# A change to a kernel

A Trainium2 kernel in raw Bass. Each change is traced through the code before it is run; then its result is given, and at the end why.

## The inputs

From the reference program:

~~~python
D_MODEL = 1024
BATCH = 1
SEQ = 512
DEPTH = 1
MEM_LEN = 256
HEAD_DIM = 64
ATTN_WIDTH = D_MODEL // 2
N_Q_HEADS = ATTN_WIDTH // HEAD_DIM
N_KV_HEADS = N_Q_HEADS // 4
Q_PER_KV = N_Q_HEADS // N_KV_HEADS
WINDOW = 128
BLOCK = 128
CONV_CH = D_MODEL // 4
CONV_WIDTH = 31
MEM_WIDTH = D_MODEL // 4
N_MEM_HEADS = MEM_WIDTH // HEAD_DIM
MIX_WIDTH = ATTN_WIDTH + CONV_CH + MEM_WIDTH
ROPE_THETA = 500000.0
ROPE_DIM = HEAD_DIM // 4
D_FF = 256 * math.ceil(8 * D_MODEL / 3 / 256)
EPS = 1e-6
Q_COLS = N_Q_HEADS * HEAD_DIM
KV_COLS = N_KV_HEADS * HEAD_DIM
GLU_COLS = 2 * CONV_CH
MQ_COLS = N_MEM_HEADS * HEAD_DIM
IN_COLS = Q_COLS + 2 * KV_COLS + GLU_COLS + MQ_COLS
SPLITS = [Q_COLS, Q_COLS + KV_COLS, Q_COLS + 2 * KV_COLS, Q_COLS + 2 * KV_COLS + GLU_COLS]
DEPTH_2 = 2
N_MIXERS = 2
N_HEADS = 16
N_KV_HEADS_2 = 4
GROUP = N_HEADS // N_KV_HEADS_2
IDX_HEADS = 8
IDX_DIM = 64
TOPK_MAX = 256
Q_BLOCK = 128
ROPE_THETA_2 = 10000.0
CONV_WIDTH_2 = 3
NORM_EPS = 1e-6
def setup_inputs(seed=0):
    out = dict(first_inputs(seed))
    for name, value in second_inputs(seed + 1).items():
        if name != "x":
            out[name + "_2"] = value
    return out
def setup_inputs(seed=0):
    import zlib
    import numpy as np
    out = dict(_drawn_inputs(seed))
    spreads = {}
    factors = {'g_q': 7.972,
     'g_k': 7.877,
     'sinks': 64.0,
     'b_dw': 3.859,
     'g_conv_ln': 2.918,
     'b_conv_ln': 8.0,
     'g_mem': 8.0,
     'g_mq': 8.0,
     'g_mk': 8.0,
     'norm1_g_2': 4.602,
     'norm2_g_2': 7.299,
     'attn_q_norm_g_2': 8.0,
     'attn_k_norm_g_2': 8.0,
     'idx_k_ln_g_2': 8.0,
     'idx_k_ln_b_2': 8.0}
    for name, (base, spread) in spreads.items():
        noise = np.random.default_rng([zlib.crc32(name.encode()), seed]).standard_normal(out[name].shape)
        drawn = base * np.exp(spread * noise) if base else spread * noise
        out[name] = __import__('jax').numpy.asarray(drawn.astype(out[name].dtype))
    for name, factor in factors.items():
        out[name] = (out[name] * factor).astype(out[name].dtype)
    return out
~~~

## The kernel

This version passes the check below. Parts that the changes do not touch are left out, as marked.

~~~python
from contextlib import ExitStack
import math
import numpy as np
import concourse.bass as bass
from concourse import mybir
ALU = mybir.AluOpType
ACT = mybir.ActivationFunctionType
F32 = mybir.dt.float32
F32R = mybir.dt.float32r
BF16 = mybir.dt.bfloat16
I32 = mybir.dt.int32
AX_X = mybir.AxisListType.X
P = 128
T = 512
D = 1024
KC = D // P
FF = 2816
FC = FF // P
M = 256
TT = T // P
MT = M // P
HD = 64
HV = HD + 1
RING = 4
LEAD = 3
WT = KC * P
# ... lines 27 to 29 left out
ADA = 512
ADA_STEPS = 2 * 6 * D // ADA
ADA_PER_FFN = 8
CONV_A = 31
CONV_B = 3
PAD_A = CONV_A - 1
# ... lines 36 to 42 left out
WI_SCALE = 8 ** -0.5 * HD ** -0.5
# ... lines 44 to 62 left out
        self.sem, self.keys, self.given = sem, list(keys), 0
        self.value = {k: n + 1 for n, k in enumerate(self.keys)}
        assert len(self.value) == len(self.keys)
    def at(self, key):
        assert self.keys[self.given] == key, (key, self.keys[self.given])
        self.given += 1
        return self.sem
def build(nc, A, out):
    ctx = ExitStack()
    with ctx:
        def sem(name):
            return ctx.enter_context(nc.semaphore(name))
# ... lines 75 to 83 left out
        ssum = keep("ssum", T)
        ada_raw = keep("ada_raw", 2 * 2 * ADA)
        ada_sum = keep("ada_sum", ADA)
        ones = keep("ones", P)
# ... lines 88 to 92 left out
        tiny = keep("tiny", 2)
# ... lines 94 to 96 left out
        sink8 = keep("sink8", 8)
# ... lines 98 to 101 left out
        wi = keep("wi", TT * 8)
# ... lines 103 to 128 left out
        def bank(n):
            return ps[:, n * T:(n + 1) * T]
        def chunk(t, k, width=T):
            return t[:, k * width:(k + 1) * width]
        def col(name, n=0, count=1):
            at = COLS[name][0] + n
            return cols[:, at:at + count]
        def f32(ap):
            return ap.bitcast(F32)
        oA_hi, oA_lo = ([chunk(o, k) for k in range(KC)] for o in (outA_hi, outA_lo))
        oB_hi, oB_lo = ([chunk(h, k) for k in range(KC)] for h in (h_hi, h_lo))
# ... lines 140 to 146 stand in the diff
        for stage, count in (("ffn0", UP_JOBS + DOWN_JOBS), ("mixA", len(TILES_A)), ("outA", KC),
                             ("ffn1", UP_JOBS + DOWN_JOBS), ("mixB", len(TILES_B)), ("outB", KC),
# ... lines 149 to 161 left out
        job_done = sem("job_done")
# ... lines 163 to 172 left out
        spread_done = sem("spread_done")
        raw_hi_done = sem("raw_hi_done")
# ... lines 175 to 180 stand in the diff
        normed = sem("normed")
        h_hi_done = sem("h_hi_done")
# ... lines 183 to 199 left out
        def has_norm(t):
            return t[:2] in ("kA", "qA", "mq", "mk", "kB", "qB", "ki")
        def has_rope(t):
            return t[:2] in ("kA", "qA", "kB", "qB", "ki", "qi")
        def is_token_major(t):
            return t[:2] in ("vA", "mv", "vB", "wi")
# ... lines 206 to 208 left out
        NORMS = [t for t in HEADS if has_norm(t) and not is_query(t)]
        SQUARES = [t for t in HEADS if has_norm(t)]
        SCALED = [t for t in HEADS if is_query(t) or t[:2] == "qi"]
        ROPES = [t for t in HEADS if has_rope(t)]
# ... lines 213 to 221 left out
        h_std = Marks(sem("h_std"), in_step_order(NORMS, 1.5))
        h_rstd = Marks(sem("h_rstd"), in_step_order(NORMS, 1.5))
        h_normed = Marks(sem("h_normed"), in_step_order(NORMS, 1.5))
        h_rot = Marks(sem("h_rot"), in_step_order(ROPES, 1.5))
        h_sin = Marks(sem("h_sin"), in_step_order(ROPES, 1.5))
        h_roped = Marks(sem("h_roped"), in_step_order(ROPES, 1.5))
        evac = Marks(sem("evac"), [t for t in TILES_A + TILES_B if is_token_major(t) or t == "ki" or t[0] == "g"])
# ... lines 229 to 236 left out
        def turn_bank(t):
            return bank(6) if t in TILES_A else tile_bank(t)
        def features_of(t):
            if t == "vA":
                return sig[:, :]
            if t[:2] == "mv":
                return sig[:, int(t[2]) * M:(int(t[2]) + 1) * M]
            return relu[0:8, 0:T] if t == "wi" else chunk(relu, int(t[2]))
        glu_done = Marks(sem("glu_done"), ["a0", "a1"])
        QUERIES = [t for t in TILES_A if is_query(t)], [t for t in TILES_B if is_query(t)]
        PAIRS = PAIRS_A + PAIRS_B
        HALVES = [pair + (half,) for pair in PAIRS for half in range(2)]
        GROUPS = [("a", n) for n in range(len(PAIRS_A) // 2)] + [("b", n) for n in range(len(PAIRS_B) // 2)]
        def keys_of(pair):
            return {"win": P if pair[2] == 0 else 2 * P, "mem": M, "dsa": (pair[2] + 1) * P}[pair[0]]
        def kept_by_dve(pair):
            return pair[0] == "dsa" and pair[2] == 3 and pair[1] % 2 == 1
# ... lines 254 to 279 left out
        u_pt_act = Marks(sem("u_pt_act"), [p for p in PAIRS if not kept_by_dve(p)])
        u_pt_dve = Marks(sem("u_pt_dve"), [p for p in PAIRS if kept_by_dve(p)])
# ... lines 282 to 292 left out
        IDX = [(b, h) for b in range(1, TT) for h in range(8)]
        i_score = Marks(sem("i_score"), IDX)
        i_relu = Marks(sem("i_relu"), IDX)
        i_sum = Marks(sem("i_sum"), IDX)
        TOPS = []
        for b in range(1, TT):
# ... lines 299 to 317 stand in the diff
        def query_column(pair):
            kind, j, b = pair
            return (j + 4 if kind == "mem" else j) * 2 * TT + b * 2
        def turned_and_kept(pair, pT, width):
            n, at = keys_of(pair), 2 * (PAIRS.index(pair) % 2) * width
# ... lines 323 to 327 left out
        def turned_of(t, qn):
            return chunk(qn, (h_rot.value[t] - 1) % 2)
        def after(eng, marks, key):
            eng.wait_ge(marks.sem, marks.value[key])
        def after_nth(eng, marks, n):
            if n >= 0:
                eng.wait_ge(marks.sem, n + 1)
        block = ctx.enter_context(nc.Block())
        @block.sync
        def _(sp):
            def load(first, i, step, src):
                slot, width = first % RING, src.shape[-1]
# ... lines 340 to 390 left out
        def _(pool):
            def ada_load(n, piece):
                pool.wait_ge(ada_sum_done, n * 8 + (2 * piece + 2))
                src = A["ada_w"][bass.ds(n, 1), :, piece * 2 * ADA:(piece + 1) * 2 * ADA]
                pool.dma_start(ada_raw[:, (piece % 2) * 2 * ADA:(piece % 2 + 1) * 2 * ADA],
                             src.rearrange("a p n -> (a p) n")).then_inc(ada_in[piece % 2], 16)
# ... lines 397 to 401 left out
            def split(first):
# ... lines 403 to 405 left out
                for half in range(2):
                    at = slot * WT + half * WT // 2
                    low = pool.tensor_tensor(w_lo[:, at:at + WT // 2], w_raw[:, at:at + WT // 2],
                                             f32(w_hi[:, at:at + WT // 2]), ALU.subtract)
                low.then_inc(w_lo_done, 1)
# ... lines 411 to 414 left out
            pool.dma_start(memx[:, :], A["mem"]).then_inc(stage_in, 16)
            pool.dma_start(matsA[:, :], A["mats"]).then_inc(stage_in, 16)
# ... lines 417 to 422 stand in the diff
            pool.wait_ge(x_done, 32)
            pool.dma_start(matsB[:, :], A["mats"]).then_inc(stage_in, 16)
            pool.dma_start(ropB[:, 0:T].bitcast(I32), A["positions_2"]).then_inc(stage_in, 16)
            for j in range(LEAD, len(TILES_B) + KC):
# ... lines 427 to 429 left out
        def _(pe):
            def product(ready, dest, pairs, first, last):
                for n, ((s_hi, s_lo), (m_hi, m_lo)) in enumerate(pairs):
# ... lines 433 to 436 left out
                    mm = pe.matmul(dest, s_lo, m_hi, start=False, stop=last and n == len(pairs) - 1)
# ... lines 438 to 445 left out
            def norm_total(n):
                pe.wait_ge(sq_done, KC * (n + 1))
                pe.wait_ge(ss_done, KC * (n + 1))
                for b in range(TT):
                    to = bank(6)[:, b:b + 1]
                    pe.matmul(to, ssum[:, b * P:(b + 1) * P], ones[:, 0:1], start=True, stop=False)
                    mm = pe.matmul(to, tmp[:, T + b * P:T + (b + 1) * P], ones[:, 0:1], start=False, stop=True)
# ... lines 453 to 556 left out
            def tile_job(tiles, stage, m, n_norm):
                t, js = tiles[m], first_job[stage] + m
                freed(tiles, m)
                take(js)
# ... lines 561 to 567 stand in the diff
                    mm = product(ready, dest, [(weights(js, k), moving(k)) for k in range(KC)], True, True)
                mm.then_inc(job_done, 1)
            def turn_tile(tiles, m):
                t = tiles[m]
                after(pe, evac, t)
                if tiles is TILES_A and t != "vA":
                    after(pe, v_done, "vA" if t == "mv0" else "mv0")
                source = features_of(t)
                rows, blocks = (8 if t == "wi" else P), (MT if t[:2] == "mv" else TT)
                for q in range(blocks):
                    mm = pe.transpose(turn_bank(t)[:, q * rows:(q + 1) * rows], source[:, q * P:(q + 1) * P],
                                      identity[0:rows, 0:rows])
                mm.then_inc(v_turned.at(t), 1)
            def head_sum(t, mats):
                after(pe, h_sq, t)
                n = h_sq.value[t] - 1
                hs = hsA if mats is matsA else hsB
# ... lines 585 to 590 stand in the diff
                        mm = pe.matmul(bank(4 if t[1] == "B" else 7)[:, at:at + 2],
                                       hs[:, (n % 2) * T + b * P:(n % 2) * T + (b + 1) * P], mats[:, P:2 * P:HD],
                                       start=True, stop=True)
# ... lines 594 to 601 stand in the diff
            def head_turn(t, mats, which, qn):
                after(pe, h_scaled if t in h_scaled.value else h_normed, t)
                n = h_rot.value[t] - 1
                after_nth(pe, h_sin, n - 1)
                at = MATS[which][0]
                pe.matmul(bank(5), mats[:, at:at + P], chunk(qn, n % 2), start=True, stop=True)\
                    .then_inc(h_rot.at(t), 1)
# ... lines 609 to 619 left out
            def pair_score(pair, q_of, k_of, ident, mask):
# ... lines 621 to 624 left out
                for half in range(2):
                    rows = slice(half * HD, (half + 1) * HD)
                    mm = pe.matmul(to[:, half, :], q_of(rows), k_of(rows), start=True, stop=mask is None)
                if mask is not None:
                    for half in range(2):
                        mm = pe.matmul(to[:, half, :], ident, mask, start=False, stop=True)
# ... lines 631 to 652 left out
            def pair_values(pair, pT, width, values_of):
# ... lines 654 to 659 left out
                for half in range(2):
# ... lines 661 to 663 left out
                    for c, v in enumerate(vs):
                        mm = pe.matmul(bank(6)[:, slot * HV:(slot + 1) * HV], pT[:, at + c * P:at + (c + 1) * P], v,
                                       start=c == 0, stop=c == len(vs) - 1)
                if X % 2 == 1:
                    mm.then_inc(o_out.at(group), 1)
            def group_turn(group):
# ... lines 670 to 674 left out
                for c in range(2):
                    at = (2 * (G % 2) + c) * P
                    mm = pe.transpose(bank(7)[:, c * P:(c + 1) * P], osb[:, at:at + P], mats[:, 0:P])
                mm.then_inc(o_turned.at(group), 1)
            pe.wait_ge(job_done, RING)
            idle(24)
            pe.wait_ge(prep, 1)
            ffn(0)
# ... lines 683 to 700 stand in the diff
                mm.then_inc(p_misc.at(what), 1)
            def sumsA(u):
# ... lines 703 to 729 left out
            after(pe, d_misc, "qnsA")
            attention(PAIRS_A, scoreA, lambda pair: pair_turn(pair, pA, M, matsA), valuesA, sumsA)
            project("outA", 2, g_lo.sem, g_lo.value[("a", 11)], oA_hi, oA_lo)
# ... lines 733 to 739 stand in the diff
                    turn_tile(TILES_B, m - 1)
                if m == 1:
                    after(pe, evac, "ki")
                    pe.matmul(bank(6), matsB[:, P:2 * P], kraw[:, :], start=True, stop=True)\
                        .then_inc(p_misc.at("ki_total"), 1)
                if m == 2:
# ... lines 746 to 764 stand in the diff
                if b and j == 0:
                    after(pe, top, (b, "mask"))
                at = starts[b] if b else 0
                pair_score(pair, lambda rows: qB[rows, j * T + b * P:j * T + (b + 1) * P],
# ... lines 769 to 778 left out
            project("outB", 4, g_lo.sem, g_lo.value[GROUPS[-1]], oB_hi, oB_lo)
# ... lines 780 to 792 left out
        def _(act):
# ... lines 794 to 890 left out
            def head_scale(t, js, gain, dest):
                if has_norm(t):
                    after(act, h_sq, t)
                else:
                    act.wait_ge(job_done, js + 1 + RING)
                if has_rope(t):
                    after_nth(act, h_sin, h_rot.value[t] - 3)
                    after_nth(act, h_rot, h_rot.value[t] - 3)
                act.activation(dest, tile_bank(t), ACT.Copy, scale=gain).then_inc(h_scaled.at(t), 1)
            def keep_tile(t, m, dest, scale=1.0):
                after(act, v_turned, t)
                of = turn_bank(t)[:, 0:{"mv": M, "wi": TT * 8}.get(t[:2], T)]
                if t != "wi":
                    of = of.rearrange("p (h d) -> p h d", d=HD)
                act.activation(dest, of, ACT.Copy, scale=scale).then_inc(v_done.at(t), 1)
            def values_place(v, first, count):
                return v[:, first * HV:(first + count) * HV].rearrange("p (h d) -> p h d", d=HV)[:, :, 0:HD]
            def query_std(which, count):
                after(act, sq_read, QUERIES[which == "B"][-1])
                act.activation(qstd[:, 0:count], bank(4 if which == "B" else 7)[:, 0:count], ACT.Sqrt, bias=tiny[:, 0:1],
                               scale=1.0 / HD).then_inc(a_misc.at("std" + which), 1)
            def head_std(t, hr):
                n = h_sq.value[t] - 1
                after(act, sq_read, t)
                if h_std.value[t] > 1:
                    after(act, h_normed, h_std.keys[h_std.value[t] - 2])
                W = M if t[:2] == "mk" else T
                act.activation(hr[:, 0:W], bank(4)[:, 0:W], ACT.Sqrt, bias=tiny[:, 0:1], scale=1.0 / HD)\
                    .then_inc(h_std.at(t), 1)
            def exp_pair(pair, p, width, qsc):
# ... lines 921 to 924 left out
                for half in range(2):
                    at = (2 * (X % 2) + half) * width
                    act.activation(p[:, at:at + n], scores_of(pair, n)[:, half, :], ACT.Exp,
                                   bias=small2(1, pair)[:, half:half + 1], scale=qsc[:, q + half:q + half + 1])\
                        .then_inc(u_exp.at(pair + (half,)), 1)
            def keep_turned(pair, pT, width):
                X, n = PAIRS.index(pair), keys_of(pair)
                after(act, u_turned, pair)
                after_nth(act, o_out, X // 2 - 1)
                act.activation(*turned_and_kept(pair, pT, width), ACT.Copy).then_inc(u_pt_act.at(pair), 1)
# ... lines 935 to 937 left out
            def group_high(group):
                after(act, o_turned, group)
                to, of = group_places(False, group)
# ... lines 941 to 952 stand in the diff
            act.wait_ge(consts_in, 16)
            act.activation(c_act[:, :], col("c", 0, KC), ACT.Silu).then_inc(prep, 1)
            act.activation(sink8[:, :], col("sinks", 0, 8), ACT.Copy).then_inc(a_misc.at("sink8"), 1)
# ... lines 956 to 968 left out
            for m in range(len(TILES_A) + 2):
                if m < len(TILES_A):
                    t = TILES_A[m]
                    if m:
                        lead(J + m)
# ... lines 974 to 979 stand in the diff
                    if t[:2] in ("vA", "mv"):
                        act.wait_ge(job_done, J + m + 1 + RING)
                        if t == "vA":
                            after(act, glu_done, "a1")
                        else:
                            after(act, v_turned, "vA")
                        act.activation(features_of(t), tile_bank(t)[:, 0:T if t == "vA" else M], ACT.Copy)\
                            .then_inc(evac.at(t), 1)
                    elif t == "g0":
                        after(act, d_misc, "g0_scaled")
                        act.activation(sig[:, :], sig[:, :], ACT.Sigmoid).then_inc(evac.at(t), 1)
                    elif t == "g1":
# ... lines 992 to 999 stand in the diff
                               turned_of(t, qnA) if t[0] == "q" else chunk(mq, int(t[2])))
                if 1 <= m <= len(TILES_A) and is_token_major(TILES_A[m - 1]):
# ... lines 1002 to 1013 stand in the diff
            def conv_part(u):
                if u == 3:
                    for c in range(2):
                        after(act, d_misc, f"ctr{c}")
                        act.activation(chunk(hsA, c), chunk(conv, c), ACT.Square).then_inc(a_misc.at(f"conv_sq{c}"), 1)
                if u == 5:
                    after(act, p_misc, "conv_var")
                    act.activation(hrA[:, :], bank(5), ACT.Sqrt, bias=tiny[:, 0:1], scale=1.0 / (2 * P))\
                        .then_inc(a_misc.at("conv_std"), 1)
                if u == 12:
                    for c in range(2):
                        after(act, d_misc, f"conv_n{c}")
                        act.activation(chunk(conv, c), chunk(conv, c), ACT.Silu, bias=col("cln_b", c))\
                            .then_inc(a_misc.at(f"conv_y{c}"), 1)
# ... lines 1028 to 1030 left out
            act.wait_ge(job_done, J + len(TILES_A) + RING)
            attention(PAIRS_A, pA, M, pTA, qscA, conv_part)
            project("outA", 2, col("g_ffn2", 0, KC))
            ffn(1, none)
            norm(3, modc[:, 0:KC])
# ... lines 1036 to 1041 stand in the diff
                    if m == 1:
                        tables("tabB", ropB, sinB, cosB)
                    if t == "ki":
                        act.wait_ge(job_done, J + m + 1 + RING)
                        act.activation(kraw[:, :], tile_bank(t), ACT.Copy).then_inc(evac.at(t), 1)
                    elif t == "wi":
                        act.wait_ge(job_done, J + m + 1 + RING)
                        act.activation(features_of(t), tile_bank(t)[0:8, :], ACT.Copy).then_inc(evac.at(t), 1)
                    elif t[:2] == "vB":
                        act.wait_ge(job_done, J + m + 1 + RING)
                        if t == "vB0":
                            after(act, v_turned, "wi")
# ... lines 1054 to 1059 stand in the diff
                if m == 2:
# ... lines 1061 to 1082 stand in the diff
            ffn(2, modc[:, 3 * KC:4 * KC])
            norm(5, modc[:, 6 * KC:7 * KC])
# ... lines 1085 to 1099 left out
        def _(dve):
            def split(first, i=0, step=4):
                slot = first % RING
                dve.wait_ge(w_hi_done, i * step + (first + 1))
                dve.tensor_tensor(chunk(w_lo, slot, WT), chunk(w_raw, slot, WT), f32(chunk(w_hi, slot, WT)),
                                  ALU.subtract).then_inc(w_lo_done, 1)
# ... lines 1106 to 1256 left out
                dve.tensor_copy(two, one.bitcast(I32)).then_inc(did("pos"), 1)
# ... lines 1258 to 1274 left out
            def head_norm(t, js, gain, hr, dest, src=None, bias=None):
                W = M if t[:2] == "mk" else T
                after(dve, h_std, t)
                dve.reciprocal(hr[:, 0:W], hr[:, 0:W]).then_inc(h_rstd.at(t), 1)
                after(dve, h_rstd, t)
                if has_rope(t):
                    after_nth(dve, h_sin, h_rot.value[t] - 3)
                if bias is None:
                    dve.scalar_tensor_tensor(dest, tile_bank(t)[:, 0:W], gain, hr[:, 0:W], ALU.mult, ALU.mult)\
                        .then_inc(h_normed.at(t), 1)
                else:
                    dve.scalar_tensor_tensor(dest, src, gain, hr[:, 0:W], ALU.mult, ALU.mult)\
                        .then_inc(d_misc.at("ki_g"), 1)
                    after(dve, d_misc, "ki_g")
                    dve.tensor_scalar(dest, dest, bias, None, ALU.add).then_inc(h_normed.at(t), 1)
# ... lines 1290 to 1325 left out
            def keep_turned(pair, pT, width):
                X = PAIRS.index(pair)
                after(dve, u_turned, pair)
                after_nth(dve, o_out, X // 2 - 1)
                dve.tensor_copy(*turned_and_kept(pair, pT, width)).then_inc(u_pt_dve.at(pair), 1)
# ... lines 1331 to 1391 left out
            dve.tensor_tensor(sig[:, :], bank(0), ssum[:, :], ALU.mult).then_inc(d_misc.at("g0_scaled"), 1)
# ... lines 1393 to 1396 left out
            GAINS = {"kA": "g_k", "mk": "g_mk"}
            taps = [(t, c) for t in range(CONV_A) for c in range(2)]
            def conv_tap(t, c):
                src = glu[:, c * (PAD_A + T) + t:c * (PAD_A + T) + t + T]
                w = col("w_dw", c * CONV_A + t)
                if t == 0:
                    dve.tensor_scalar(bank(2 + c), src, w, col("b_dw", c), ALU.mult, ALU.add).then_inc(d_conv.at((t, c)), 1)
                else:
                    after(dve, d_conv, (t - 1, c))
                    dve.scalar_tensor_tensor(chunk(conv, c) if t == CONV_A - 1 else bank(2 + c), src, w, bank(2 + c),
                                             ALU.mult, ALU.add).then_inc(d_conv.at((t, c)), 1)
            for m in range(len(TILES_A) + 2):
                if m < len(TILES_A):
                    t = TILES_A[m]
                    if t == "a0":
                        a0 = glu[:, PAD_A:PAD_A + T]
                        dve.wait_ge(job_done, J + m + 1 + RING)
                        dve.tensor_tensor(a0, bank(1), ssum[:, :], ALU.mult).then_inc(d_misc.at("a0_scaled"), 1)
                        after(dve, evac, "g0")
                        after(dve, d_misc, "a0_scaled")
                        dve.tensor_tensor(a0, sig[:, :], a0, ALU.mult).then_inc(glu_done.at(t), 1)
                    if t == "a1":
                        c = int(t[1])
                        after(dve, evac, f"g{c}")
                        dve.wait_ge(job_done, J + m + 1 + RING)
# ... lines 1422 to 1460 stand in the diff
                if u == 2:
                    after(dve, p_misc, "conv_total")
                    for c in range(2):
                        dve.scalar_tensor_tensor(chunk(conv, c), bank(5), -1.0 / (2 * P), chunk(conv, c), ALU.mult,
                                                 ALU.add).then_inc(d_misc.at(f"ctr{c}"), 1)
                if u in (7, 8):
                    part = hrA[:, (u - 7) * T // 2:(u - 6) * T // 2]
                    after(dve, a_misc, "conv_std")
                    dve.reciprocal(part, part).then_inc(d_misc.at(f"conv_rstd{u - 7}"), 1)
                if u == 9:
                    after(dve, d_misc, "conv_rstd1")
                    for c in range(2):
                        dve.scalar_tensor_tensor(chunk(conv, c), chunk(conv, c), col("cln_g", c), hrA[:, :], ALU.mult,
                                                 ALU.mult).then_inc(d_misc.at(f"conv_n{c}"), 1)
# ... lines 1475 to 1505 left out
            def take_top(b, r):
                n = (b + 1) * P
                s = score[:, starts[b]:starts[b] + n]
                if r == 0:
                    after(dve, i_sum, (b, 7))
                    at = MATS["mask"][0] + P
                    dve.tensor_tensor(s[:, n - P:n], s[:, n - P:n], matsB[:, at:at + P], ALU.add)\
                        .then_inc(top.at((b, "tri")), 1)
                after(dve, top, (b, "tri") if r == 0 else (b, r - 1, "take"))
                dve.max(top8[:, :], s).then_inc(top.at((b, r, "max")), 1)
                after(dve, top, (b, r, "max"))
                dve.match_replace(s, top8[:, :], s, TAKEN).then_inc(top.at((b, r, "take")), 1)
                if r == ROUNDS - 1:
                    after(dve, top, (b, r, "take"))
                    dve.tensor_scalar(dmask[:, starts[b]:starts[b] + n], s, TAKEN / 2, MASKED, ALU.is_gt, ALU.mult)\
                        .then_inc(top.at((b, "mask")), 1)
            for m in range(len(TILES_B) + 2):
                if m == 0:
                    tables("tabB", ropB, col("freq_b"))
                    ones_beside(vB, 4 * TT).then_inc(d_misc.at("onesB"), 1)
                    narrow("B", matsB, ident16B, mask16B)
                if m == 3:
                    after(dve, a_misc, ("tabB", "cos"))
                if m == 1:
# ... lines 1530 to 1544 stand in the diff
                    t = TILES_B[m - 2]
                    whole_of = {"kB": kB, "qB": qB, "qi": qi}[t[:2]]
# ... lines 1547 to 1552 stand in the diff
            query_inverse("B", 8 * len(QUERIES[1]), qscB, qnsB)
            attention(PAIRS_B, qnsB, pTB, T, osbB, topB)
# ... lines 1555 to 1601 left out
        for which, width, theta, n in ((2, 16, 500000.0, 0), (3, HD, 10000.0, 1)):
# ... lines 1603 to 1622 left out
def layout(v):
# ... lines 1624 to 1648 left out
    for n, (gate, up, down, l) in enumerate(ffns):
        a[f"gate{n}"], a[f"up{n}"], a[f"down{n}"] = tiles(g[gate][l]), tiles(g[up][l]), tiles(g[down][l])
    w = g["w_in"][0]
    q, k, vv, u, mq = np.split(w, [512, 640, 768, 1280], axis=1)
# ... lines 1653 to 1659 stand in the diff
    w = g["attn_w_in_2"][0]
    q, k, vv, qi, ki, wi = np.split(w, [1024, 1280, 1536, 2048, 2112], axis=1)
# ... lines 1662 to 1685 left out
~~~

## The check

Each version is built for the chip and then run in the instruction-level simulator with its race detector on. The run must end, and the outputs must be finite and agree with the reference within bounds. A version can fail by a data race, a semaphore race, a deadlock, NaN or inf, wrong values, a read of memory that it has not written, or a refusal by the build. The simulator fills memory that was never written with NaN and refuses most reads of bytes that still belong to an earlier tile. The race detector takes semaphore waits and drains, with what follows from them, as order. Queue order serves between TensorE's matmuls and transposes, except in the row-tile case below; on another engine it does not order a compute instruction's write after an earlier compute instruction's read, whatever the distance. It also counts as data races, when nothing orders them, two engines on one PSUM bank and 32-partition quadrant, reads included; two matmuls from different row tiles of one tiling mode into one bank and quadrant; and two Pool instructions in which different Q7 cores both read or both write the same 16 partitions, the cores being counted from each operand's start partition. A wait on an engine's compute instruction covers its earlier compute instructions. Most reads of SBUF or PSUM bytes last written under another tensor's name are refused, padding included.

## Change 1, to the kernel above

~~~diff
--- before.py
+++ after.py
@@ -140,7 +140,7 @@
         yC_hi, yC_lo = ([chunk(y, k) for k in range(KC)] for y in (y_hi, y_lo))
         PAIRS_A = [("win", j, b) for j in range(4) for b in range(TT)] + [("mem", j, b) for j in range(2) for b in range(TT)]
         PAIRS_B = [("dsa", j, b) for b in range(TT) for j in range(8)]
-        TILES_A = ["g0", "a0", "g1", "a1", "vA", "kA", "qA0", "qA1", "qA2", "qA3", "mq0", "mq1",
+        TILES_A = ["g0", "a0", "kA", "g1", "a1", "vA", "qA0", "qA1", "qA2", "qA3", "mq0", "mq1",
                    "mk0", "mk1", "mv0", "mv1"]
         TILES_B = ["ki", "wi", "qi0", "qi1", "qi2", "qi3", "vB0", "vB1", "kB0", "kB1"] + [f"qB{t}" for t in range(8)]
         first_job, at = {}, 0
@@ -175,6 +175,7 @@
         raw_lo_done = sem("raw_lo_done")
         raw_read = sem("raw_read")
         rstd_kept = sem("rstd_kept")
+        mem_low = sem("mem_low")
         gate_scaled = sem("gate_scaled")
         up_scaled = sem("up_scaled")
         identity_in = sem("identity_in")
@@ -299,19 +300,19 @@
             TOPS += [(b, "tri")] + [(b, r, s) for r in range(ROUNDS) for s in ("max", "take")] + [(b, "mask")]
         top = Marks(sem("top"), TOPS)
         ROUND_LIST = [(b, r) for b in range(1, TT) for r in range(ROUNDS)]
-        TOP_EARLY = 34
+        TOP_EARLY = 36
         def index_step(m):
-            return IDX[(m - 8) * 3:(m - 7) * 3] if 8 <= m < 16 else []
+            return IDX[(m - 8) * 4:(m - 7) * 4] if 8 <= m < 14 else []
         starts = {1: 0, 2: 2 * P, 3: 5 * P}
         TAB = ["ang", "turns", "whole", "r1", "r2", "r3", "clamp"]
         d_conv = Marks(sem("d_conv"), [(t, c) for t in range(CONV_A) for c in range(2)])
         d_misc = Marks(sem("d_misc"),
-                       ["g0_scaled", "a0_scaled", "mem_sum"] + [("tabA", s) for s in ["pos"] + TAB] + ["onesA", "ident16A", "mask16A", "mem_rstd"] +
-                       [("mem", k) for k in range(KC)] + ["mem_lo"] +
+                       ["g0_scaled", "a0_scaled"] + [("tabA", s) for s in ["pos"] + TAB] + ["onesA", "ident16A", "mask16A", "mem_rstd"] +
+                       [("mem", k) for k in range(KC)] +
                        ["qinvA", "qscA", "qnsA", "ctr0", "ctr1", "conv_rstd0", "conv_rstd1", "conv_n0", "conv_n1", "geff0", "geff1"] +
                        [("tabB", s) for s in ["pos"] + TAB] + ["onesB", "ident16B", "mask16B", "ki_ctr", "ki_g", "qinvB", "qscB", "qnsB", "geff2", "geff3"])
         a_misc = Marks(sem("a_misc"),
-                       ["sink8", "mem_sq", ("tabA", "sin"), ("tabA", "abs"), ("tabA", "cos"), "mem_std", "mem_hi", "stdA",
+                       ["sink8", "mem_sq", "mem_std", ("tabA", "sin"), ("tabA", "abs"), ("tabA", "cos"), "mem_hi", "stdA",
                         "conv_sq0", "conv_sq1", "conv_std", "conv_y0", "conv_y1",
                         ("tabB", "sin"), ("tabB", "abs"), ("tabB", "cos"), "stdB"])
         p_misc = Marks(sem("p_misc"), ["mem_total", "conv_total", "conv_var", "ki_total"])
@@ -417,6 +418,11 @@
             pool.dma_start(ropA[:, 0:T].bitcast(I32), A["positions"]).then_inc(stage_in, 16)
             for j in range(LEAD, len(TILES_A) + KC):
                 split(first_job["mixA"] + j)
+                if j == 9:
+                    after(pool, a_misc, "mem_hi")
+                    for k in range(4):
+                        low = pool.tensor_tensor(chunk(mh_lo, k), chunk(memx, k), f32(chunk(mh_hi, k)), ALU.subtract)
+                    low.then_inc(mem_low, 1)
             ada_steps(1)
             for j in range(LEAD):
                 split(first_job["mixB"] + j)
@@ -561,7 +567,7 @@
                 ready = (lambda k: pe.wait_ge(h_lo_done, n_norm * KC + k + 1)) if m == 2 else None
                 dest = tile_bank(t)
                 if t[:2] in ("mk", "mv"):
-                    after(pe, d_misc, "mem_lo")
+                    pe.wait_ge(mem_low, 1)
                     mm = product(None, dest[:, 0:M], [(weights(js, k), (chunk(mh_hi, k, M), chunk(mh_lo, k, M)))
                                                       for k in range(KC)], True, True)
                 else:
@@ -585,6 +591,8 @@
                 if is_query(t):
                     if t == "qB0":
                         after(pe, h_std, "kB1")
+                    if t == "qA0":
+                        after(pe, a_misc, "mem_std")
                     q = QUERIES[t[1] == "B"].index(t)
                     for b in range(TT):
                         at = q * 2 * TT + b * 2
@@ -594,8 +602,6 @@
                     mm.then_inc(sq_read.at(t), 1)
                     return
                 after_nth(pe, h_std, h_std.value[t] - 2)
-                if t == "kA":
-                    after(pe, a_misc, "mem_std")
                 W = M if t[:2] == "mk" else T
                 pe.matmul(bank(4)[:, 0:W], mats[:, P:2 * P], hs[:, (n % 2) * T:(n % 2) * T + W],
                           start=True, stop=True).then_inc(sq_read.at(t), 1)
@@ -683,18 +689,19 @@
             first_two(first_job["mixA"], 1)
             pe.wait_ge(stage_in, 48)
             for m in range(1, len(TILES_A) + 2):
+                if m >= 2 and has_rope(TILES_A[m - 2]):
+                    head_turn(TILES_A[m - 2], matsA, "pair_a", qnA)
                 if 2 <= m < len(TILES_A):
                     tile_job(TILES_A, "mixA", m, 1)
                 if 1 <= m <= len(TILES_A) and is_token_major(TILES_A[m - 1]):
                     turn_tile(TILES_A, m - 1)
-                if m >= 1 and m - 1 < len(TILES_A) and has_norm(TILES_A[m - 1]):
+                if m - 1 < len(TILES_A) and has_norm(TILES_A[m - 1]):
                     head_sum(TILES_A[m - 1], matsA)
-                if m >= 2 and has_rope(TILES_A[m - 2]):
-                    head_turn(TILES_A[m - 2], matsA, "pair_a", qnA)
-                if m == 4:
-                    after(pe, d_misc, "mem_sum")
-                    pe.matmul(bank(4)[:, 0:M], ones[:, :], ssum[:, 0:M], start=True, stop=True)\
-                        .then_inc(p_misc.at("mem_total"), 1)
+                if m == 2:
+                    after(pe, a_misc, "mem_sq")
+                    for k in range(KC):
+                        mm = pe.matmul(bank(7)[:, 0:M], ones[:, :], chunk(qA, k, M), start=k == 0, stop=k == KC - 1)
+                    mm.then_inc(p_misc.at("mem_total"), 1)
             def conv_sums(what, src):
                 for c in range(2):
                     mm = pe.matmul(bank(5), ones[:, :], chunk(src, c), start=c == 0, stop=c == 1)
@@ -733,7 +740,25 @@
             ffn(1)
             first_two(first_job["mixB"], 3)
             pe.wait_ge(stage_in, 80)
+            def index_pair(pair):
+                I = IDX.index(pair[0])
+                after_nth(pe, i_relu, I - 1)
+                for half, (b, h) in enumerate(pair):
+                    n = (b + 1) * P
+                    rows = slice(half * HD, (half + 1) * HD)
+                    pe.matmul(bank(6 + half)[:, 0:n], qi[rows, (h // 2) * T + b * P:(h // 2) * T + (b + 1) * P],
+                              ki[rows, 0:n], start=True, stop=True).then_inc(i_score.at((b, h)), 1)
             for m in range(1, len(TILES_B) + 2):
+                if m == 8:
+                    after(pe, h_roped, "qi3")
+                if index_step(m):
+                    index_pair(index_step(m)[0:2])
+                if m == 3:
+                    head_turn("ki", matsB, "pair_b", qnB)
+                if m >= 3 and has_rope(TILES_B[m - 2]):
+                    head_turn(TILES_B[m - 2], matsB, "pair_b", qnB)
+                if index_step(m):
+                    index_pair(index_step(m)[2:4])
                 if 2 <= m < len(TILES_B):
                     tile_job(TILES_B, "mixB", m, 3)
                 if 1 <= m <= len(TILES_B) and is_token_major(TILES_B[m - 1]):
@@ -746,19 +771,6 @@
                     head_sum("ki", matsB)
                 if 2 <= m <= len(TILES_B) and has_norm(TILES_B[m - 1]):
                     head_sum(TILES_B[m - 1], matsB)
-                if m == 3:
-                    head_turn("ki", matsB, "pair_b", qnB)
-                if m >= 3 and has_rope(TILES_B[m - 2]):
-                    head_turn(TILES_B[m - 2], matsB, "pair_b", qnB)
-                if m == 8:
-                    after(pe, h_roped, "qi3")
-                for b, h in index_step(m):
-                    n = (b + 1) * P
-                    I = IDX.index((b, h))
-                    after_nth(pe, i_relu, I - 2)
-                    rows = slice((h % 2) * HD, (h % 2 + 1) * HD)
-                    pe.matmul(bank(6 + I % 2)[:, 0:n], qi[rows, (h // 2) * T + b * P:(h // 2) * T + (b + 1) * P],
-                              ki[rows, 0:n], start=True, stop=True).then_inc(i_score.at((b, h)), 1)
             def scoreB(pair):
                 _, j, b = pair
                 n = (b + 1) * P
@@ -941,12 +953,12 @@
                 act.activation(to, of, ACT.Copy).then_inc(g_hi.at(group), 1)
             def attention(pairs, p, width, pT, qsc, others):
                 for u in range(len(pairs) + 5):
+                    if 2 <= u < len(pairs) + 2 and not kept_by_dve(pairs[u - 2]):
+                        keep_turned(pairs[u - 2], pT, width)
                     if u < len(pairs):
                         exp_pair(pairs[u], p, width, qsc)
                         if u % 2 and pairs[u][0] == "win":
                             sink_exp(group_of(pairs[u]))
-                    if 2 <= u < len(pairs) + 2 and not kept_by_dve(pairs[u - 2]):
-                        keep_turned(pairs[u - 2], pT, width)
                     if u >= 5 and u % 2 == 1:
                         group_high(group_of(pairs[u - 4]))
                     others(u)
@@ -974,6 +986,9 @@
                     if m == 1:
                         act.activation(qA[:, :], memx[:, :], ACT.Square).then_inc(a_misc.at("mem_sq"), 1)
                     if m == 3:
+                        after(act, p_misc, "mem_total")
+                        act.activation(ssum[:, M:2 * M], bank(7)[:, 0:M], ACT.Sqrt, bias=tiny[:, 0:1], scale=1.0 / D)\
+                            .then_inc(a_misc.at("mem_std"), 1)
                         tables("tabA", ropA, sinA, cosA)
                     if has_norm(t):
                         head_square(t, J + m, hsA)
@@ -992,8 +1007,6 @@
                         act.wait_ge(job_done, J + m + 1 + RING)
                         after(act, glu_done, "a0")
                         act.activation(sig[:, :], tile_bank(t), ACT.Sigmoid).then_inc(evac.at(t), 1)
-                if 1 <= m and m - 1 < len(TILES_A) and TILES_A[m - 1] in h_std.value:
-                    head_std(TILES_A[m - 1], hrA)
                 if m < len(TILES_A) and is_query(TILES_A[m]):
                     t = TILES_A[m]
                     head_scale(t, J + m, col("g_q" if t[0] == "q" else "g_mq"),
@@ -1002,12 +1015,10 @@
                     t = TILES_A[m - 1]
                     keep_tile(t, m - 1, values_place(vA, 0, 2 * TT) if t == "vA" else
                               values_place(mv, int(t[2]) * 2 * MT, 2 * MT))
+                if 1 <= m and m - 1 < len(TILES_A) and TILES_A[m - 1] in h_std.value:
+                    head_std(TILES_A[m - 1], hrA)
                 if m == 13:
                     query_std("A", 8 * len(QUERIES[0]))
-                if m == 5:
-                    after(act, p_misc, "mem_total")
-                    act.activation(ssum[:, M:2 * M], bank(4)[:, 0:M], ACT.Sqrt, bias=tiny[:, 0:1], scale=1.0 / D)\
-                        .then_inc(a_misc.at("mem_std"), 1)
                 if m == 7:
                     after(act, d_misc, ("mem", KC - 1))
                     act.activation(mh_hi[:, :], memx[:, :], ACT.Copy).then_inc(a_misc.at("mem_hi"), 1)
@@ -1036,6 +1047,13 @@
             act.wait_ge(stage_in, 80)
             J = first_job["mixB"]
             for m in range(len(TILES_B) + 2):
+                for b, h in index_step(m):
+                    n = (b + 1) * P
+                    I = IDX.index((b, h))
+                    after(act, i_score, (b, h))
+                    after_nth(act, i_sum, I - 2)
+                    act.activation(relu[:, (I % 2) * T:(I % 2) * T + n], bank(6 + I % 2)[:, 0:n], ACT.Relu)\
+                        .then_inc(i_relu.at((b, h)), 1)
                 if m < len(TILES_B):
                     t = TILES_B[m]
                     lead(J + m)
@@ -1054,6 +1072,15 @@
                         act.activation(features_of(t), tile_bank(t), ACT.Copy).then_inc(evac.at(t), 1)
                     elif has_norm(t):
                         head_square(t, J + m, hsB)
+                if m < len(TILES_B) and TILES_B[m][:2] in ("qB", "qi"):
+                    t = TILES_B[m]
+                    head_scale(t, J + m, col("g_q2") if t[:2] == "qB" else 1.0, turned_of(t, qnB))
+                if 1 <= m <= len(TILES_B) and is_token_major(TILES_B[m - 1]):
+                    t = TILES_B[m - 1]
+                    if t == "wi":
+                        keep_tile(t, m - 1, wi[:, :], WI_SCALE)
+                    else:
+                        keep_tile(t, m - 1, values_place(vB, int(t[2]) * 2 * TT, 2 * TT))
                 if m == 1:
                     after(act, d_misc, "ki_ctr")
                     head_square("ki", J, hsB, src=kraw[:, :])
@@ -1061,22 +1088,6 @@
                     head_std("ki", hrB)
                 if 2 <= m <= len(TILES_B) and TILES_B[m - 1] in h_std.value:
                     head_std(TILES_B[m - 1], hrB)
-                if 1 <= m <= len(TILES_B) and is_token_major(TILES_B[m - 1]):
-                    t = TILES_B[m - 1]
-                    if t == "wi":
-                        keep_tile(t, m - 1, wi[:, :], WI_SCALE)
-                    else:
-                        keep_tile(t, m - 1, values_place(vB, int(t[2]) * 2 * TT, 2 * TT))
-                if m < len(TILES_B) and TILES_B[m][:2] in ("qB", "qi"):
-                    t = TILES_B[m]
-                    head_scale(t, J + m, col("g_q2") if t[:2] == "qB" else 1.0, turned_of(t, qnB))
-                for b, h in index_step(m):
-                    n = (b + 1) * P
-                    I = IDX.index((b, h))
-                    after(act, i_score, (b, h))
-                    after_nth(act, i_sum, I - 2)
-                    act.activation(relu[:, (I % 2) * T:(I % 2) * T + n], bank(6 + I % 2)[:, 0:n], ACT.Relu)\
-                        .then_inc(i_relu.at((b, h)), 1)
             query_std("B", 8 * len(QUERIES[1]))
             attention(PAIRS_B, pB, T, pTB, qscB, lambda u: None)
             project("outB", 4)
@@ -1422,39 +1433,31 @@
                         dve.tensor_tensor(glu[:, c * (PAD_A + T) + PAD_A:(c + 1) * (PAD_A + T)], sig[:, :], tile_bank(t),
                                           ALU.mult).then_inc(glu_done.at(t), 1)
                 if m == 4:
-                    after(dve, glu_done, "a1")
-                if 4 <= m < 16:
-                    for t, c in taps[(m - 4) * len(taps) // 12:(m - 3) * len(taps) // 12]:
-                        conv_tap(t, c)
-                if m >= 1 and m - 1 < len(TILES_A) and TILES_A[m - 1] in h_normed.value:
-                    t = TILES_A[m - 1]
-                    dest = chunk(mk, int(t[2]), M) if t[:2] == "mk" else turned_of(t, qnA)
-                    head_norm(t, J + m - 1, col(GAINS[t[:2]]), hrA, dest)
+                    after(dve, a_misc, ("tabA", "cos"))
                 if m >= 2 and has_rope(TILES_A[m - 2]):
                     t = TILES_A[m - 2]
                     head_rope(t, qnA, ropA, sinA, cosA, kA[:, :] if t == "kA" else chunk(qA, int(t[2])))
+                if m == 5:
+                    after(dve, glu_done, "a1")
+                if 5 <= m < 16:
+                    for t, c in taps[(m - 5) * len(taps) // 11:(m - 4) * len(taps) // 11]:
+                        conv_tap(t, c)
                 if m == 2:
                     tables("tabA", ropA, col("freq_a"))
                     ones_beside(vA, 2 * TT)
                     ones_beside(mv, 4 * MT).then_inc(d_misc.at("onesA"), 1)
                     narrow("A", matsA, ident16A, mask16A)
-                if m == 6:
-                    after(dve, a_misc, ("tabA", "cos"))
-                if m == 1:
-                    after(dve, a_misc, "mem_sq")
-                    dve.tensor_reduce(ssum[:, 0:M], qA[:, :].rearrange("p (k t) -> p t k", k=KC), AX_X, ALU.add)\
-                        .then_inc(d_misc.at("mem_sum"), 1)
-                if m == 6:
+                if m == 5:
                     after(dve, a_misc, "mem_std")
                     dve.reciprocal(ssum[:, M:2 * M], ssum[:, M:2 * M]).then_inc(d_misc.at("mem_rstd"), 1)
                     after(dve, d_misc, "mem_rstd")
                     for k in range(KC):
                         dve.scalar_tensor_tensor(chunk(memx, k, M), chunk(memx, k, M), col("g_mem", k), ssum[:, M:2 * M],
                                                  ALU.mult, ALU.mult).then_inc(d_misc.at(("mem", k)), 1)
-                if m == 8:
-                    after(dve, a_misc, "mem_hi")
-                    dve.tensor_tensor(mh_lo[:, :], memx[:, :], f32(mh_hi[:, :]), ALU.subtract)\
-                        .then_inc(d_misc.at("mem_lo"), 1)
+                if m >= 1 and m - 1 < len(TILES_A) and TILES_A[m - 1] in h_normed.value:
+                    t = TILES_A[m - 1]
+                    dest = chunk(mk, int(t[2]), M) if t[:2] == "mk" else turned_of(t, qnA)
+                    head_norm(t, J + m - 1, col(GAINS[t[:2]]), hrA, dest)
                 if m == len(TILES_A) - 1:
                     query_inverse("A", 8 * len(QUERIES[0]), qscA, qnsA)
             def conv_part(u):
@@ -1530,15 +1533,6 @@
                     after(dve, p_misc, "ki_total")
                     dve.scalar_tensor_tensor(kraw[:, :], bank(6), -1.0 / HD, kraw[:, :], ALU.mult, ALU.add)\
                         .then_inc(d_misc.at("ki_ctr"), 1)
-                if m == 2:
-                    head_norm("ki", J, col("ln_g"), hrB, turned_of("ki", qnB), src=kraw[:, :], bias=col("ln_b"))
-                if 11 <= m < 20:
-                    for b, r in ROUND_LIST[4 * (m - 11):min(4 * (m - 10), TOP_EARLY)]:
-                        take_top(b, r)
-                if 2 <= m <= len(TILES_B):
-                    t = TILES_B[m - 1]
-                    if t in h_normed.value:
-                        head_norm(t, J + m - 1, col("g_k2"), hrB, turned_of(t, qnB))
                 if m == 3:
                     head_rope("ki", qnB, ropB, sinB, cosB, ki[:, :])
                 if m >= 3 and has_rope(TILES_B[m - 2]):
@@ -1547,6 +1541,15 @@
                     head_rope(t, qnB, ropB, sinB, cosB, chunk(whole_of, int(t[2])))
                 for b, h in index_step(m):
                     index_sum(b, h)
+                if 10 <= m < 19:
+                    for b, r in ROUND_LIST[4 * (m - 10):min(4 * (m - 9), TOP_EARLY)]:
+                        take_top(b, r)
+                if m == 2:
+                    head_norm("ki", J, col("ln_g"), hrB, turned_of("ki", qnB), src=kraw[:, :], bias=col("ln_b"))
+                if 2 <= m <= len(TILES_B):
+                    t = TILES_B[m - 1]
+                    if t in h_normed.value:
+                        head_norm(t, J + m - 1, col("g_k2"), hrB, turned_of(t, qnB))
             def topB(u):
                 for b, r in ROUND_LIST[TOP_EARLY + u:TOP_EARLY + u + 1]:
                     take_top(b, r)
@@ -1653,7 +1656,7 @@
     order = [h for j in range(4) for h in (j, j + 4)]
     ua, ug = u[:, 0:2 * P], u[:, 2 * P:]
     q = heads_apart(q, 1, order)
-    w = np.concatenate([ug[:, :P], ua[:, :P], ug[:, P:], ua[:, P:], vv, k, q, mq, g["w_mem_kv"][0]], axis=1)
+    w = np.concatenate([ug[:, :P], ua[:, :P], k, ug[:, P:], ua[:, P:], vv, q, mq, g["w_mem_kv"][0]], axis=1)
     a["w_mix"] = tiles(w)
     w = g["w_out"][0]
     a["w_out"] = tiles(np.concatenate([heads_apart(w[:512], 0, order), w[512:]], axis=0))
~~~

### Trace

1. Hunks in order.
   - TILES_A: `kA` moves to index 2; `layout` moves its columns to match.
   - New semaphore `mem_low`.
   - TOP_EARLY goes 34→36, and `index_step` gives four heads per step for m 8..13.
   - The `d_misc` key list loses `mem_sum` and `mem_lo`, and the `a_misc` key list is reordered.
   - Pool makes `mh_lo` at j==9, and PE waits on `mem_low`.
   - The `mem_std` wait moves to `qA0`.
   - PE mixA: `head_turn` moves first, and the memory total goes from `qA` into bank 7.
   - PE mixB: `index_pair` and `head_turn` now come before `tile_job` and `turn_tile`.
   - ACT attention: `keep_turned` comes before `exp_pair`.
   - ACT mixA: `mem_std` at m==3, written to `ssum[:, M:2*M]`; `head_std` later.
   - ACT mixB: index relu first, with `keep_tile` and `head_scale` before `head_std`.
   - DVE mixA and mixB: ropes, taps, tops and norms are reordered.

2. Tile order. `g0, a0, kA, g1, a1, vA` matches the concatenation `ug0, ua0, k, ug1, ua1, vv`, followed by q, mq and the memory kv. The counts agree.

3. Mark order. DVE emits tabA at m=2, then onesA, ident16A, mask16A, and mem_rstd with the mem keys at m=5. ACT emits mem_sq at m=1, mem_std then sin/abs/cos at m=3, and mem_hi at m=7. Both follow the new key lists.

4. Pool's `mh_lo`. `chunk(mh_lo, k)` has width 512 and k runs 0..3, giving 2048 = 8*256 columns, so all of it is written. Pool waits for `mem_hi`, and ACT issued that after `("mem", KC - 1)`, so both inputs are complete. The increment on the last instruction covers the earlier ones. At j==9 Pool needs ACT m=7, which needs weights only up to about job 6, already split. No cycle appears.

5. kA dependency loop. PE m=3 does `head_sum("kA")`, ACT's end of m=3 does `head_std`, DVE m=3 does `head_norm`, PE m=4 does `head_turn`, and DVE m=4 ropes. ACT's tables at m=3 need DVE m=2. The chain moves forward.

6. Does the moved `mem_std` overwrite `ssum` too early? DVE reads it at m=1: `dve.tensor_tensor(a0, bank(1), ssum[:, :], ALU.mult)`. Formerly `mem_total` waited on `mem_sum`, a DVE instruction after that read. Now PE waits only on `mem_sq`, from ACT. The ACT write at m==3 waits on `mem_total`. The printed waits of ACT up to there include `g0_scaled` and the kA job, but not `a0_scaled`. `freed(tiles, 2)` is left out; if it concerns only tile 0's bank, nothing orders the read against this write. This stays a possible race, resting in part on unseen lines.

7. Memory total in bank 7. The next printed user of bank 7 is the query sum of `qA0`, which now waits on `mem_std`, the reader of bank 7. That pair closes. The dtypes of `qA` and `ones` are in lines left out.

8. Index pairs on PE. The first pair has rows 0:64 into bank 6 and rows 64:128 into bank 7. The row tiles differ but so do the banks, so there is no conflict. `after_nth(pe, i_relu, I - 1)` clears both banks of the previous pair. For IDX there are 6*4 = 24 entries, steps 8..13, all covered.

9. Index cycle test at m=9. The second pair needs relus 4 and 5. These need sums 2 and 3 from DVE's m=8, which come after DVE's rope of tile 6 or earlier. PE issued that turn before. No deadlock.

10. Who else uses `relu`? `features_of(t)` returns `chunk(relu, int(t[2]))` for vB0 and vB1, so vB1 occupies columns 512:1024. TILES_B[7] is vB1. ACT at m=7 writes it: `act.activation(features_of(t), tile_bank(t), ACT.Copy)`. PE transposes it in `turn_tile(TILES_B, m - 1)` at m=8.

11. Old order at m=8. PE ran `turn_tile` before the index matmuls, and ACT ran `keep_tile` (`after(act, v_turned, t)`) before the index relus. So the relu buffer was free before overwriting.

12. New order at m=8, PE: `index_pair` for I=0,1; `head_turn` if the tile has rope (TILES_B[6] is vB0, none); `index_pair` for I=2,3; `tile_job` for kB0; then `turn_tile` of vB1. ACT at m=8 starts with the relus, whose destination is `relu[:, (I % 2) * T:(I % 2) * T + n]`. For b=1, n=256. I=1 writes columns 512:768 with waits `i_score` (1,1) and `i_sum` I-2 (none at -1). Neither depends on vB1's transpose.

13. Order against PE's read. The second pair waits `after_nth(pe, i_relu, 1)`, so relu I=1 is complete before PE reaches `turn_tile`. Vector features of vB1 in columns 512:768 are therefore always replaced by index scores, on every schedule. Next, relu I=3 writes the same 512:768. It waits for `i_score` of (1,3), given before `turn_tile`, and `i_sum` of I=1, from DVE. PE's transpose read of `source[:, q*P:(q+1)*P]` for q=0,1 waits only on `evac` of vB1 and its own earlier waits; none is relu 3. ACT waits for `v_turned` of vB1 only later, in `keep_tile`. So write and read are unordered: a data race, with wrong values besides. Could `freed` or `take` for kB0 at m=8 order the read after relu 3? kB0 reuses a bank and a weight slot of earlier jobs, and relu 3 frees neither.

14. Remaining places. In attention, `keep_turned` now precedes `exp_pair`; the turn of pair u-2 needs only exps already issued, provided PE's left-out attention order lags as the marks suggest. `take_top` at m=10 needs sum (1,7), done at m=9. 36 early rounds are 9 steps of four, m 10..18, and `topB` continues at 36.

15. Weighing. The certain fault is the relu buffer being reused before vB1 is transposed: the values are damaged and ACT's I=3 write is unordered with PE's read. The `ssum` overwrite of step 6 is a possible earlier race of the same kind. Since the race detector is on during the run, a data race is expected to be reported before any output comparison.

Verdict before the run: it fails with a data race (chance of passing: 4 in 100).

### Result

The version failed with a data race.

~~~text
RaceCondition: Single-core race (core 0)
WRITE(ssum) without proper synchronization with prior op READ(ssum) which is DVE instruction #289, but this WRITE is only synchronized with DVE instructions through #286.
Prior Instruction I-9363 : DVE TensorTensor wait:S[job_done]>=82 out=[dt.float32@glu_set+30:[[1084, 128], [1, 512]]] in=[dt.float32@ps_set+512:[[4096, 128], [1, 512]], dt.float32@ssum_set:[[512, 128], [1, 512]]] op=AluOpType.mult  update:S[d_misc]++1
Current Instruction I-7047 : ACT Activation wait:S[p_misc]>=1 out=[dt.float32@ssum_set+256:[[512, 128], [1, 256]]] in=[dt.float32@ps_set+3584:[[4096, 128], [1, 256]], dt.float32@tiny_set:[[2, 128], [1, 1]], 0.0009765625, 0] func=ActivationFunctionType.Sqrt  update:S[a_misc]++1
~~~

## Trying a fix

Step 6 found it: DVE #289 is the `a0_scaled` read of `ssum`, while the ACT `mem_std` write, waiting on `p_misc`, is ordered only through DVE #286. ACT must wait for `a0_scaled`. Steps 12 and 13's `relu` reuse is mended too: index steps start after `vB1` is turned.

~~~diff
--- before.py
+++ after.py
@@ -303,5 +303,5 @@
         TOP_EARLY = 36
         def index_step(m):
-            return IDX[(m - 8) * 4:(m - 7) * 4] if 8 <= m < 14 else []
+            return IDX[(m - 9) * 4:(m - 8) * 4] if 9 <= m < 15 else []
         starts = {1: 0, 2: 2 * P, 3: 5 * P}
         TAB = ["ang", "turns", "whole", "r1", "r2", "r3", "clamp"]
@@ -988,4 +988,5 @@
                     if m == 3:
                         after(act, p_misc, "mem_total")
+                        after(act, d_misc, "a0_scaled")
                         act.activation(ssum[:, M:2 * M], bank(7)[:, 0:M], ACT.Sqrt, bias=tiny[:, 0:1], scale=1.0 / D)\
                             .then_inc(a_misc.at("mem_std"), 1)
~~~

`a0_scaled` is issued at DVE m=1 and needs only an earlier job, so the wait adds no cycle. ACT's `keep_tile` of `vB1` at m=8 waits for its transpose, before relus at m=9. All 24 heads still fit in steps 9 to 14, and DVE issues the sum of (1,7) before `take_top` at m=10. Left-out bank and attention waits remain the main risk. Chance of passing: 77 in 100.

The patched version passed the check.

The passing run confirms that the reported `ssum` race is gone, and it met no fault in the shifted index steps; the patched version was not run on a chip. The patch cures the fault. The `index_step` hunk mends the `relu` reuse by starting one step later, which gives up the change's index work at m=8; no run tested that hunk alone. The left-out waits that the forecast feared raised nothing.

## Why change 1 failed

The rule is that a write on one engine needs a wait that reaches, directly or through other waits, another engine's earlier read of the same bytes. It comes from the message and from the Trainium skill's overview, which has engines synchronise only through semaphores.

The older kernel had at least two protections. Besides the lost wait on `mem_sum`, ACT passed `after(act, glu_done, "a0")` in the `g1` branch at m=2, well before its write at m=5. The change moves the write to m=3, and moving `kA` ahead puts `g1` at m=3 too, where its branch follows the write.

A chip is exposed too: if DVE lags, up to half of its scale row becomes memory deviations. Not run.

The trace in hindsight. The forecast was right. Step 6 found the reported pair and the lost `mem_sum` order. It left the pair possible because `freed` is not printed, and the message settles that no hidden wait orders it. Step 6 did not name the old `g1` wait on `glu_done`.

Step 15 put the `relu` fault first. That fault is a second real one by the printed lines, though no run reported it. The patched version does not have it: ACT waits in `keep_tile` at m=8 for vB1's transpose, and its first index relu comes at m=9.

Step 13 guessed at `freed` and `take`, and step 14 at PE's attention order. Step 4 is off in one number: `TILES_A[7]` is `qA1`, which ACT squares and scales with `J + m` at m=7 before `mem_hi`, so ACT needs job 7 and not only job 6. Pool has passed that job by j==9, so its conclusion of no cycle is unchanged. The steps that decide the case, 6, 12 and 13, hold.

To carry over. When a change deletes or moves a semaphore wait, or moves a write ahead of one, list which earlier reads that wait covered, and check that the next writer of each such buffer still has a wait reaching them. Do the same for a scratch buffer whose reader moves behind a new writer.
